# A change to a kernel

A Trainium2 kernel in raw Bass. Each change is traced through the code before it is run; then its result is given, and at the end why.

## The inputs

From the reference program:

~~~python
D_MODEL = 1024
BATCH = 1
SEQ = 512
DEPTH = 2
DEC_BATCH = 8
DEC_SEQ = 8
PAST_LEN = 2048
PAGE_SIZE = 128
N_A_LAYERS = DEPTH // 2
N_B_LAYERS = DEPTH - N_A_LAYERS
D_FF = 2816
EXPAND = 2
D_INNER = EXPAND * D_MODEL
SSM_HEAD_DIM = 64
SSM_HEADS = D_INNER // SSM_HEAD_DIM
SSM_GROUPS = 4
SSM_D_STATE = 128
CONV_WIDTH = 4
CONV_DIM = D_INNER + 2 * SSM_GROUPS * SSM_D_STATE
D_IN_PROJ = D_INNER + CONV_DIM + SSM_HEADS
SSD_CHUNK = 128
WINDOW = 128
ATT_HEAD_DIM = 64
N_Q_HEADS = D_MODEL // ATT_HEAD_DIM
N_KV_HEADS = 4
Q_PER_KV = N_Q_HEADS // N_KV_HEADS
NORM_EPS = 1e-5
kernel_name = 'hybrid_ssd_swa_yoco_step'
_drawn_inputs = setup_inputs
def setup_inputs(seed: int = 0) -> dict:
    key = jax.random.key(seed)
    ks = iter(jax.random.split(key, 32))
    f32 = jnp.float32
    def nrm(shape, scale):
        return jax.random.normal(next(ks), shape, f32) * scale
    def gain(shape):
        return 1.0 + 0.05 * jax.random.normal(next(ks), shape, f32)
    dt0 = jnp.exp(jax.random.uniform(next(ks), (N_A_LAYERS, SSM_HEADS), f32,
                                     math.log(1e-3), math.log(1e-1)))
    return {
        'x_prompt': nrm((BATCH, SEQ, D_MODEL), 1.0),
        'x_sample': nrm((DEC_BATCH, DEC_SEQ, D_MODEL), 1.0),
        'state_ssm': nrm((N_A_LAYERS, DEC_BATCH, SSM_HEADS, SSM_HEAD_DIM, SSM_D_STATE), 0.1),
        'state_conv': nrm((N_A_LAYERS, DEC_BATCH, CONV_WIDTH - 1, CONV_DIM), 1.0),
        'cache_k_win': nrm((DEC_BATCH, WINDOW, N_KV_HEADS, ATT_HEAD_DIM), 1.0),
        'cache_v_win': nrm((DEC_BATCH, WINDOW, N_KV_HEADS, ATT_HEAD_DIM), 1.0),
        'ffn1_norm': gain((DEPTH, D_MODEL)),
        'ffn1_w_gu': nrm((DEPTH, D_MODEL, 2 * D_FF), D_MODEL ** -0.5),
        'ffn1_w_down': nrm((DEPTH, D_FF, D_MODEL), D_FF ** -0.5),
        'mix_norm': gain((DEPTH, D_MODEL)),
        'ffn2_norm': gain((DEPTH, D_MODEL)),
        'ffn2_w_gu': nrm((DEPTH, D_MODEL, 2 * D_FF), D_MODEL ** -0.5),
        'ffn2_w_down': nrm((DEPTH, D_FF, D_MODEL), D_FF ** -0.5),
        'ssm_w_in': nrm((N_A_LAYERS, D_MODEL, D_IN_PROJ), D_MODEL ** -0.5),
        'ssm_conv_w': jax.random.uniform(next(ks), (N_A_LAYERS, CONV_WIDTH, CONV_DIM), f32, -0.5, 0.5),
        'ssm_conv_b': nrm((N_A_LAYERS, CONV_DIM), 0.02),
        'ssm_dt_bias': dt0 + jnp.log(-jnp.expm1(-dt0)),
        'ssm_a_log': jnp.log(jax.random.uniform(next(ks), (N_A_LAYERS, SSM_HEADS), f32, 1.0, 16.0)),
        'ssm_d': gain((N_A_LAYERS, SSM_HEADS)),
        'ssm_gate_norm': gain((N_A_LAYERS, D_INNER)),
        'ssm_w_out': nrm((N_A_LAYERS, D_INNER, D_MODEL), D_INNER ** -0.5),
        'kv_norm': gain((D_MODEL,)),
        'w_kv': nrm((D_MODEL, 2 * N_KV_HEADS * ATT_HEAD_DIM), D_MODEL ** -0.5),
        'attn_w_q': nrm((N_B_LAYERS, D_MODEL, N_Q_HEADS * ATT_HEAD_DIM), D_MODEL ** -0.5),
        'attn_sinks': nrm((N_B_LAYERS, N_Q_HEADS), 0.5),
        'attn_w_o': nrm((N_B_LAYERS, N_Q_HEADS * ATT_HEAD_DIM, D_MODEL), (N_Q_HEADS * ATT_HEAD_DIM) ** -0.5),
        'final_norm': gain((D_MODEL,)),
    }
def setup_inputs(seed=0):
    import zlib
    import numpy as np
    out = dict(_drawn_inputs(seed))
    spreads = {}
    factors = {'ffn2_norm': 2.807, 'attn_sinks': 3.584}
    for name, (base, spread) in spreads.items():
        noise = np.random.default_rng([zlib.crc32(name.encode()), seed]).standard_normal(out[name].shape)
        drawn = base * np.exp(spread * noise) if base else spread * noise
        out[name] = __import__('jax').numpy.asarray(drawn.astype(out[name].dtype))
    for name, factor in factors.items():
        out[name] = (out[name] * factor).astype(out[name].dtype)
    return out
~~~

## The kernel

This version passes the check below. Parts that the changes do not touch are left out, as marked.

~~~python
from contextlib import ExitStack
import numpy as np
import concourse.bass as bass
from concourse import mybir
F32 = mybir.dt.float32
F32R = mybir.dt.float32r
ALU = mybir.AluOpType
ACT = mybir.ActivationFunctionType
P = 128
D_MODEL, D_FF = 1024, 2816
SEQ, DEC_BATCH, DEC_SEQ = 512, 8, 8
S = DEC_BATCH * DEC_SEQ
T = SEQ + S
HALF = T // 2
NK = D_MODEL // P
NF = D_FF // P
D_INNER, HEADS, HEAD_DIM, GROUPS, D_STATE = 2048, 32, 64, 4, 128
CONV = 4
NX = D_INNER // P
NXBC = NX + 2 * GROUPS
L = 128
NC = SEQ // L
KVH, QH, HD, WINDOW = 4, 16, 64, 128
# ... lines 24 to 27 left out
G_GATE, G_D, G_CONVB, G_CONVW = 64, 80, 96, 120
NPARAM = G_CONVW + CONV * NXBC
C_ONES, C_IDENT, C_TRI, C_TRI_S, C_STRICT_S, C_BLOCK = 0, 128, 256, 384, 448, 512
NCONST = 516
# ... lines 32 to 36 left out
CBUF = 3 + SEQ + DEC_BATCH * (3 + DEC_SEQ)
# ... lines 38 to 49 left out
PLAN = unit_plan()
def tile_plan():
    plan, m = {}, 0
    for name, tiles in [("gu0", 2 * NF), ("down0", NK), ("dt", 1), ("bc", 2 * GROUPS + 1), ("xz", 2 * NX), ("out", NK),
                        ("gu1", 2 * NF), ("down1", NK), ("kv", 4), ("gu2", 2 * NF), ("down2", NK), ("q", NK),
                        ("o", NK), ("gu3", 2 * NF), ("down3", NK)]:
# ... lines 56 to 86 left out
        self.nc, self.at = nc, at
# ... lines 88 to 92 left out
def build(nc, w, x_in, params, consts, att_consts, dt_params, conv_state, ssm_state, ssm_state_t, cache_kt, cache_v,
          cache_kv, y_out, ssm_p_out, ssm_s_out, conv_p_out, conv_s_out, kwin_p_out, vwin_p_out, kv_kept_out,
          kv_new_out, cum_rows):
    with ExitStack() as ctx:
# ... lines 97 to 106 left out
        cst = sb("cst", [P, NCONST])
        sqsum = sb("sqsum", [P, T])
        eps = sb("eps", [P, 1])
        th = sb("th", [P, CBUF])
# ... lines 111 to 119 left out
        ffn.at = arena + 4 * T * (2 * NF + 4) - 4 * 3 * HALF - 4 * T
        part = ffn("part", [P, 3, HALF])
# ... lines 122 to 132 left out
        assert arena + 4 * T * 2 * NF <= ffn.at - 4 * 3 * HALF - 4 * T
        firstsq = nc.alloc_sbuf_tensor_at("firstsq", [P, NK - 1, T], F32, offset=arena + 4 * T * (NF - NK + 1))
        mam = Map(nc, arena)
        yall = mam("yall", [P, NX, T])
# ... lines 137 to 143 stand in the diff
        xdd = mam("xdd", [P, NC + 1, P])
        yo = nc.alloc_sbuf_tensor_at("yo", [P, T], F32, offset=mam.at - 4 * P * (NC + 1))
        hT = nc.alloc_sbuf_tensor_at("hT", [P, NC - 1, P], F32, offset=mam.at - 4 * P * (NC + 1))
        ys = nc.alloc_sbuf_tensor_at("ys", [P, 2, P], F32, offset=mam.at - 4 * P * 2)
        hst = mam("hst", [P, NC, P])
        h0s = mam("h0s", [P, DEC_BATCH, P])
# ... lines 150 to 163 stand in the diff
        cnew = mam("cnew", [P, NXBC, 3])
        pre = Map(nc, arena)
        BT = pre("BT", [P, GROUPS, T])
        dtp = pre("dtp", [2 * HEADS, T])
        dts = [pre(f"dts{i}", [HEADS, T]) for i in range(5)]
        dtprm = pre("dtprm", [HEADS, 4])
        arow = pre("arow", [HEADS, T])
# ... lines 171 to 200 left out
        psum = ctx.enter_context(nc.psum_tensor("psum", [P, 8, 512], F32))
        acc = psum[:, 0:4, :]
        nrm = psum[:, 4:6, :]
        bank = [psum[:, b, :] for b in range(8)]
        def sem(name):
            return ctx.enter_context(nc.semaphore(name))
# ... lines 207 to 242 left out
        conv_done = sem("conv_done")
# ... lines 244 to 247 left out
        dt_turned = sem("dt_turned")
        dt_kept = sem("dt_kept")
        b_turned, cb_done = sem("b_turned"), sem("cb_done")
        b_kept = sem("b_kept")
        cb_kept = sem("cb_kept")
        bm_ready = sem("bm_ready")
        z_tanh, z_ready = sem("z_tanh"), sem("z_ready")
        x_turned = sem("x_turned")
        cum_done, cum_kept, rows_stored = sem("cum_done"), sem("cum_kept"), sem("rows_stored")
        a_loaded = sem("a_loaded")
        gap_ready, e_ready, e2_ready = sem("gap_ready"), sem("e_ready"), sem("e2_ready")
        xdt_ready, xdd_ready = sem("xdt_ready"), sem("xdd_ready")
        m_ready = sem("m_ready")
        s_ready, ss_ready = sem("s_ready"), sem("ss_ready")
        h_step = sem("h_step")
        h0_loaded, h0t_loaded = sem("h0_loaded"), sem("h0t_loaded")
        h0_decayed = sem("h0_decayed")
        ss_final = sem("ss_final")
# ... lines 266 to 268 left out
        skip_ready = sem("skip_ready")
# ... lines 270 to 290 left out
        def operand(ph, p):
            if p < 3:
                return ophi_own[:, p, :], oplo_own[:, p, :], op_raw[0][:, p, :]
            s, at = (PLAN[ph] + (p - 3) // 2) % 2, (p - 3) % 2 * NK // 2 * P
            own = slice(at, at + NK // 2 * P)
# ... lines 296 to 300 left out
        def raw_wait(engine, n, step=0):
# ... lines 302 to 322 left out
        def column(at, c, stride=1):
            return prm[:, at + c * stride:at + c * stride + 1] if isinstance(c, int) else prm[:, bass.ds(c * stride + at, 1)]
# ... lines 325 to 331 left out
        def _(sp):
# ... lines 333 to 376 left out
            for half in range(2):
                cols = slice(half * HALF, (half + 1) * HALF)
                for i, (a, b) in enumerate(Y_PARTS):
                    sp.wait_ge(y_ready, len(Y_PARTS) * half + i + 1)
                    sp.dma_start(y_out[:, a:b, cols], ybuf[:, a:b, cols]).then_inc(y_stored, 16)
            sp.wait_ge(y_stored, 16 * 2 * len(Y_PARTS))
        ident = cst[:, C_IDENT:C_IDENT + P]
# ... lines 384 to 390 stand in the diff
                s = n % 2
                pe.wait_ge(weights_lo, n + step + 1)
                last = None
                for k in range(width):
# ... lines 395 to 397 left out
                    for i, (wt, m) in enumerate(products):
# ... lines 399 to 468 left out
            def gate_up(ph, with_norm=True):
# ... lines 470 to 479 left out
                def seven(i, first=False):
                    at = before + i
# ... lines 482 to 521 left out
            def residual(ph, widths, hi, lo, ready, before, kwise=False, done=0, last=False):
# ... lines 523 to 536 left out
                if last:
                    at = 2 * per * (NK // 2 - 1)
# ... lines 539 to 561 left out
            def b_c_product(g):
                pe.wait_ge(conv_done, 2 * (GROUPS + g) + 2)
                if g == 1:
                    pe.wait_ge(cum_kept, 5)
                if g:
                    pe.wait_ge(b_kept, 2 * g)
# ... lines 568 to 574 stand in the diff
                pe.wait_ge(dt_kept, 2)
                pe.matmul(bank[4][0:S, 0:S], BT[:, g, SEQ:T], CT[:, g, SEQ:T], start=True, stop=True).then_inc(cb_done, 1)
            def turn_dt():
                pe.wait_ge(dt_dve, 7)
# ... lines 579 to 585 stand in the diff
                pe.wait_ge(cb_kept, 2)
                for c in range(NC):
                    pe.matmul(bank[5][0:HEADS, c * L:(c + 1) * L], dT[:, c, HEADS:], tri, start=True, stop=True)
# ... lines 589 to 596 stand in the diff
                    pe.wait_ge(b_kept, 2 * GROUPS)
                    pe.wait_ge(cb_kept, 2 * GROUPS)
                else:
                    pe.wait_ge(hT_ready, p)
# ... lines 601 to 607 stand in the diff
                    pe.wait_ge(h_step, 4 * p)
                    pe.wait_ge(y_step, 5 * p - 2)
                    pe.wait_ge(ss_final, p)
                if p in (6, 10, 14):
                    pe.wait_ge(gvar, p // 4)
                for c in range(NC):
# ... lines 614 to 622 stand in the diff
                pe.wait_ge(xdt_ready, 2 * p + 2)
                for c in range(NC - 1):
                    last = pe.transpose(bank[5][:, c * P:(c + 1) * P], hst[:, c, :], ident)
                last.then_inc(h_turned, 1)
            def outputs(p, g):
                pe.wait_ge(h0t_loaded, 16 * p + 16)
                pe.wait_ge(h_step, 4 * p + 4)
                for r in range(2):
                    tokens = slice(SEQ + r * S // 2, SEQ + (r + 1) * S // 2)
                    for j in range(4):
                        last = pe.matmul(bank[2][32 * j:32 * j + 32, r * P:(r + 1) * P], CT[:, g, tokens], h0T[:, 4 * r + j, :],
                                         start=True, stop=True)
                last.then_inc(ys_raw, 1)
                pe.wait_ge(hT_ready, p + 1)
                pe.wait_ge(m_ready, p + 1)
                for c in range(1, NC):
                    pe.matmul(bank[6][:, (c - 1) * L:c * L], hT[:, c - 1, :], CT[:, g, c * L:(c + 1) * L],
# ... lines 640 to 646 stand in the diff
                        pe.matmul(bank[7][rows, cols], xdt[:, c, rows], E[p % 2][:, h, cols], start=True, stop=True)
                pe.wait_ge(ys_kept, p + 1)
                for r in range(2):
                    last = pe.transpose(bank[2][:, 192 + 160 * r:192 + 160 * r + P], ys[:, r, :], ident)
                last.then_inc(ssd_done, 1)
            def heads():
                n, m = PLAN["xz"], TILE["xz"]
                def body(p, g, first=False, more=True, stats=None):
# ... lines 655 to 669 left out
                    turn_states(p)
                    if more:
                        half_unit(n + 3, 2 * p, 0, 1)
                    outputs(p, g)
                    if stats is not None:
                        pe.wait_ge(ss_final, p + 1)
                        group_sum(stats, 3)
                cumulate()
                pe.wait_ge(evicted, m)
                half_unit(n, 0, 1, 0)
                b_c_product(1)
# ... lines 681 to 701 left out
            def group_sum(g, b):
# ... lines 703 to 705 left out
                pe.matmul(bank[b], cst[:, C_ONES:C_ONES + P], gsum[:, g, 0:SEQ], start=True, stop=True)
                pe.matmul(bank[b + 1][:, 0:S], cst[:, C_ONES:C_ONES + P], gsum[:, g, SEQ:T], start=True,
                          stop=True).then_inc(gnorm_sum, 1)
            def mixer_out():
                out_products(0, 6, 8)
                pe.wait_ge(y_step, 5 * NX - 2)
                pe.wait_ge(ss_final, NX)
                out_products(1, 0, 6)
                group_sum(GROUPS - 1, 6)
                out_products(1, 6, 8)
                out_products(0, 8, 12)
                out_products(1, 8, 12)
# ... lines 718 to 730 left out
            def scores(j, kp):
                pe.wait_ge(evicted, TILE["q"] + j + 3)
                for c in range(NC):
                    at = 2 * L * c
                    keys = slice(max(c - 1, 0) * L, (c + 1) * L)
                    lo_col = at if c else L
                    for h in range(2):
                        rows = slice(HD * h, HD * (h + 1))
# ... lines 739 to 810 left out
            def weigh_samples():
                pe.wait_ge(vsam_loaded, 16)
                for b in range(DEC_BATCH):
                    pe.wait_ge(spt_ready, b // 4 + 1)
                    for kv in range(KVH):
                        kp, rows = kv // 2, slice(HD * (kv % 2), HD * (kv % 2 + 1))
# ... lines 817 to 820 left out
                for kv in range(KVH):
                    kp, rows = kv // 2, slice(HD * (kv % 2), HD * (kv % 2 + 1))
# ... lines 823 to 864 left out
        def _(act):
# ... lines 866 to 988 left out
            def last_gained(k, cols=slice(0, T)):
                act.activation(ybuf[:, k, cols], x[:, k, cols], ACT.Copy,
                               scale=prm[:, G_FINAL + k:G_FINAL + k + 1] if isinstance(k, int)
# ... lines 992 to 1010 left out
            def conv_act(c, cacc=cacc):
                act.wait_ge(conv_step, 4 * c + 4)
                act.activation(th[:, 0:CLEN], cacc[:, 0:CLEN], ACT.Tanh).then_inc(conv_tanh, 1)
            def b_and_c():
# ... lines 1015 to 1017 left out
                for c in range(2 * GROUPS):
                    acc_c = (cacc, cacc2)[c % 2]
                    act.wait_ge(evicted, TILE["bc"] + c + 3)
                    if c >= 2:
                        act.wait_ge(conv_done, 2 * c - 2)
                    act.activation(acc_c[:, 0:CLEN], cbuf[:, 0:CLEN], ACT.Identity, scale=column(G_CONVW, NX + c, CONV),
                                   bias=column(G_CONVB, NX + c)).then_inc(conv_step, 1)
# ... lines 1025 to 1027 left out
                    if c:
                        act.wait_ge(conv_done, 2 * c)
# ... lines 1030 to 1034 left out
            def softplus(part):
                s1, e, u, ln, r = dts
                if part == 0:
# ... lines 1038 to 1040 left out
                    act.activation(dtprm[:, 2:3], dtprm[:, 1:2], ACT.Exp).then_inc(dt_act, 1)
                    act.wait_ge(dt_act, 1)
                    act.activation(e[:], e[:], ACT.Exp, scale=-1.0).then_inc(dt_act, 1)
                else:
# ... lines 1045 to 1047 left out
                    act.activation(r[:], ln[:], ACT.Exp, scale=-1.0).then_inc(dt_act, 1)
            def keep_b(g):
# ... lines 1050 to 1056 stand in the diff
                act.activation(arow[:, SEQ:T], bank[6][0:HEADS, 0:S], ACT.Copy).then_inc(cum_kept, 1)
# ... lines 1058 to 1064 stand in the diff
                seqs = cbuf[:, 3 + SEQ:CBUF].rearrange("p (b r) -> p b r", b=DEC_BATCH)
                act.activation(seqs[:, :, 0:3], cstate[:, c, :, :], ACT.Copy).then_inc(past_kept, 1)
            def conv_tap(c, ci, tile):
                act.wait_ge(evicted, tile + 3)
                act.wait_ge(past_kept, c)
                act.wait_ge(conv_done, 2 * ci)
                act.activation(cacc[:, 0:CLEN], cbuf[:, 0:CLEN], ACT.Identity, scale=column(G_CONVW, c, CONV),
                               bias=column(G_CONVB, c)).then_inc(conv_step, 1)
            def exponentials(p):
                e, e2 = E[p % 2], E2[p % 2]
                act.wait_ge(a_loaded, 16 * p + 16)
                if p >= 2:
                    act.wait_ge(ssd_done, p - 1)
                    act.wait_ge(y_step, 5 * (p - 2) + 3)
                    act.wait_ge(h0_decayed, 2 * p - 2)
                for h in range(2):
                    for c in range(NC):
                        act.activation(e[:, h, c * L:(c + 1) * L], A[:, h, c * L:(c + 1) * L], ACT.Relu,
                                       bias=acol[:, c, 2 * p + h:2 * p + h + 1], scale=-1.0).then_inc(gap_ready, 1)
                    act.activation(e[0:S, h, SEQ:T], A[0:S, h, SEQ:T], ACT.Relu,
                                   bias=acol[0:S, NC, 2 * p + h:2 * p + h + 1], scale=-1.0).then_inc(gap_ready, 1)
                for h in range(2):
                    rows = slice(h * HEAD_DIM, (h + 1) * HEAD_DIM)
                    act.activation(e2[rows, :], A[rows, h, :], ACT.Exp).then_inc(e2_ready, 1)
                act.wait_ge(gap_ready, 2 * (NC + 1) * (p + 1))
                act.wait_ge(e2_ready, 2 * p + 2)
                act.activation(e[:], e[:], ACT.Exp, scale=-1.0).then_inc(e_ready, 1)
            def heads():
                n = PLAN["xz"]
                def body(p, first=False, more=True, stats=None):
# ... lines 1095 to 1100 left out
                    act.activation(hT[:], bank[5][:, 0:(NC - 1) * P].rearrange("p (c n) -> p c n", c=NC - 1),
                                   ACT.Copy).then_inc(hT_ready, 1)
                    act.wait_ge(ys_raw, p + 1)
                    act.activation(ys[:].rearrange("p r n -> p (r n)"), bank[2][:, 0:2 * P], ACT.Copy).then_inc(ys_kept, 1)
# ... lines 1105 to 1116 left out
                def gate(p):
                    act.wait_ge(evicted, TILE["xz"] + 2 * p + 4)
                    act.wait_ge(conv_done, 2 * (p + 2 * GROUPS) + 2)
                    act.activation(th[:, 0:T], yall[:, p, :], ACT.Tanh).then_inc(z_tanh, 1)
                def skip(p):
# ... lines 1122 to 1128 stand in the diff
                exponentials(0)
                conv_act(2 * GROUPS)
# ... lines 1131 to 1136 left out
            def high_part(i):
# ... lines 1138 to 1142 left out
                act.activation(yhi[:, t, :], yall[:, t, :], ACT.Copy, scale=column(G_GATE, t)).then_inc(y_hi, 1)
            def square(p):
# ... lines 1145 to 1149 left out
                act.activation(square_of(p), yall[:, p, :], ACT.Square).then_inc(ysq, 1)
            def group_log(g, b):
                act.wait_ge(gnorm_sum, g + 1)
                act.activation(gsum[:, g, :], psum[:, b:b + 2, :].rearrange("p b n -> p (b n)")[:, 0:T], ACT.Ln,
                               scale=float(GROUPS) / D_INNER, bias=eps[:]).then_inc(gvar, 1)
            def group_root(g):
                act.wait_ge(gvar, g + 1)
                act.activation(gsum[:, g, :], gsum[:, g, :], ACT.Exp, scale=-0.5).then_inc(grstd, 1)
# ... lines 1158 to 1284 left out
        def _(dve):
# ... lines 1286 to 1297 left out
            def normed(k, gain):
                at = Braw[:, B11:T4 + 1:T4 - B11, k, :] if k < NK // 2 else Braw[:, B21:B22 + 1:B22 - B21, k - NK // 2, :]
# ... lines 1300 to 1497 left out
            def last_tiles(n, per, scale):
# ... lines 1499 to 1502 left out
                dve.scalar_tensor_tensor(tile, out_of(0), scale, tile, ALU.mult, ALU.add).then_inc(evicted, 1)
                for a in range(per - 1, per + 1):
                    split_lo(n + 2 + a, 0)
                for half in range(2):
                    cols = slice(half * HALF, (half + 1) * HALF)
                    dve.wait_ge(half_done, half + 1)
                    dve.scalar_tensor_tensor(x[:, NK - 1, cols], acc[:, 2 + half, 0:HALF], scale, x[:, NK - 1, cols], ALU.mult,
                                             ALU.add).then_inc(x_last, 1)
# ... lines 1511 to 1521 left out
            def seq_rows(buf):
                return buf[:, 3 + SEQ:CBUF].rearrange("p (b r) -> p b r", b=DEC_BATCH)[:, :, 0:DEC_SEQ]
            def conv_in(c, ci, pair, past=True):
                dve.wait_ge(conv_saved, 2 * ci)
                seqs = cbuf[:, 3 + SEQ:CBUF].rearrange("p (b r) -> p b r", b=DEC_BATCH)
# ... lines 1527 to 1531 left out
                dve.tensor_tensor(seqs[:, :, 3:3 + DEC_SEQ],
                                  acc[:, 2 * pair + 1, SEQ - HALF:HALF].rearrange("p (b t) -> p b t", b=DEC_BATCH),
                                  rstd[:, SEQ:T].rearrange("p (b t) -> p b t", b=DEC_BATCH), ALU.mult).then_inc(evicted, 1)
            def conv_taps(c, ci, tile, on_act=False, cacc=cacc):
                dve.wait_ge(evicted, tile + 3)
                if not on_act:
                    dve.tensor_scalar(cacc[:, 0:CLEN], cbuf[:, 0:CLEN], column(G_CONVW, c, CONV), column(G_CONVB, c), ALU.mult,
                                      ALU.add).then_inc(conv_step, 1)
                for tap in range(1, CONV):
# ... lines 1541 to 1552 stand in the diff
                n, m = PLAN["bc"], TILE["bc"]
                rms(NORM["dt"])
# ... lines 1555 to 1578 left out
            def evict_dt():
                dve.wait_ge(units_done, PLAN["dt"] + 1)
                dve.tensor_tensor(halves(dts[0][:]), psum[0:HEADS, 0:2, 0:HALF],
                                  halves(rstd[0:HEADS, :]), ALU.mult).then_inc(evicted, 1)
            def softplus(part):
                s1, e, u, ln, r = dts
                if part == 0:
                    dve.wait_ge(evicted, TILE["dt"] + 3)
                    dve.wait_ge(dt_act, 3)
                    dve.tensor_scalar(s1[:], s1[:], dtprm[:, 0:1], 0.0, ALU.add, ALU.max).then_inc(dt_dve, 1)
                    dve.tensor_scalar(u[:], e[:], 1.0, None, ALU.add).then_inc(dt_dve, 1)
                    dve.wait_ge(dt_dve, 2)
                    dve.scalar_tensor_tensor(e[:], u[:], -1.0, e[:], ALU.add, ALU.subtract).then_inc(dt_dve, 1)
# ... lines 1592 to 1595 left out
                dve.tensor_tensor(s1[:], s1[:], ln[:], ALU.add).then_inc(dt_dve, 1)
                dve.wait_ge(dt_dve, 5)
                dve.tensor_tensor(dtp[0:HEADS, :], s1[:], e[:], ALU.subtract).then_inc(dt_dve, 1)
                dve.wait_ge(dt_dve, 6)
                dve.tensor_scalar(dtp[HEADS:2 * HEADS, :], dtp[0:HEADS, :], dtprm[:, 2:3], -1.0, ALU.mult,
                                  ALU.mult).then_inc(dt_dve, 1)
# ... lines 1602 to 1608 stand in the diff
                                  bank[7][:, :].rearrange("p (c t) -> p c t", c=NC),
                                  tri.unsqueeze(1).to_broadcast([P, NC, L]), ALU.mult).then_inc(cb_kept, 1)
                dve.tensor_tensor(cbm[0:S, g, SEQ:T], bank[4][0:S, 0:S], tri_s, ALU.mult).then_inc(cb_kept, 1)
            def heads():
# ... lines 1613 to 1615 left out
                def weighted(p, first):
                    dve.wait_ge(x_turned, p + 1)
                    if not first:
                        dve.wait_ge(ssd_done, p)
                    dt = dT[:, :, 0:HEADS].rearrange("p c (j h) -> p c j h", h=2)[:, :, p, :]
# ... lines 1621 to 1638 stand in the diff
                        dve.wait_ge(hp_stored, 16 * p)
                    dve.tensor_copy(hst[:, 0, :], bank[2][:, 0:P]).then_inc(h_step, 1)
                    for c in range(1, NC):
                        dve.wait_ge(h_step, 4 * p + c)
                        dve.scalar_tensor_tensor(hst[:, c, :], hst[:, c - 1, :], E2[p % 2][:, c * L + L - 1:c * L + L],
                                                 bank[2][:, c * P:(c + 1) * P], ALU.mult, ALU.add).then_inc(h_step, 1)
                def gated(p, more):
                    dve.wait_ge(ssd_done, p + 1)
                    dve.wait_ge(skip_ready, p + 1)
                    dve.tensor_tensor(yd[:, 0:SEQ], yd[:, 0:SEQ], bank[7][:, :], ALU.add).then_inc(y_step, 1)
                    dve.tensor_tensor(yd[:, SEQ:T], yd[:, SEQ:T], bank[6][:, 448:512], ALU.add).then_inc(y_step, 1)
                    dve.tensor_tensor(yo[:, L:SEQ], bank[6][:, 0:SEQ - L], E2[p % 2][:, L:SEQ], ALU.mult)
                    dve.tensor_tensor(yo[:, SEQ:T].rearrange("p (r b t) -> p r b t", r=2, b=4),
                                      bank[2][:, 192:512].rearrange("p (r b m) -> p r b m", r=2, b=4)[:, :, :, 0:DEC_SEQ],
# ... lines 1653 to 1655 left out
                    dve.tensor_tensor(yd[:, L:T], yd[:, L:T], yo[:, L:T], ALU.add).then_inc(y_step, 1)
# ... lines 1657 to 1660 left out
                    dve.tensor_tensor(yall[:, p, :], yd[:], yall[:, p, :], ALU.mult).then_inc(y_step, 1)
# ... lines 1662 to 1667 left out
                def gate(p):
                    dve.wait_ge(z_tanh, p + 1)
                    dve.scalar_tensor_tensor(yall[:, p, :], th[:, 0:T], 1.0, yall[:, p, :], ALU.add,
                                             ALU.mult).then_inc(z_ready, 1)
                def body(p, g, first=False, more=True):
# ... lines 1673 to 1676 left out
                        split_lo(n + 4, 2 * p)
                    chain(p, first)
                    dve.wait_ge(xdd_ready, 2 * p + 2)
                    dve.tensor_tensor(E[p % 2][:], E[p % 2][:], cbm[:, g, :].unsqueeze(1).to_broadcast([P, 2, T]),
                                      ALU.mult).then_inc(m_ready, 1)
                    if more:
                        conv_taps(j, j + 2 * GROUPS, m + 2 * p + 2, on_act=True)
                    dve.wait_ge(ss_ready, p + 1)
                    dve.wait_ge(h0_decayed, 2 * p + 2)
                    dve.tensor_tensor(h0s[:].rearrange("p b n -> p (b n)").rearrange("p (a n) -> p a n", a=2), psum[:, 3:5, :],
                                      h0s[:].rearrange("p b n -> p (b n)").rearrange("p (a n) -> p a n", a=2),
                                      ALU.add).then_inc(ss_final, 1)
                    if more:
# ... lines 1690 to 1696 stand in the diff
                        low_part(7)
                    gated(p, more)
# ... lines 1699 to 1707 left out
                conv_in(0, 2 * GROUPS, 1)
                conv_taps(0, 2 * GROUPS, m)
# ... lines 1710 to 1716 stand in the diff
                weighted(0, True)
                for p in range(NX):
                    body(p, p // 4, first=p == 0, more=p < NX - 1)
            def normed_y(t, g, done):
                dve.wait_ge(grstd, g + 1)
                dve.wait_ge(yn_ready, done)
                dve.tensor_tensor(yall[:, t, :], yall[:, t, :], gsum[:, g, :], ALU.mult).then_inc(yn_ready, 1)
# ... lines 1724 to 1835 left out
            def sample_weights():
                for part in range(2):
                    own = slice(4 * part, 4 * part + 4)
# ... lines 1839 to 1885 left out
        def _(pool):
# ... lines 1887 to 1903 left out
            def prepare_mixer():
# ... lines 1905 to 1910 left out
                pool.memset(cbm[:, :, SEQ:T], 0.0).then_inc(cleared, 1)
                for e in E:
                    pool.memset(e[:, :, SEQ:T], 0.0).then_inc(cleared, 1)
                pool.memset(dT[:, NC, :], 0.0).then_inc(cleared, 1)
# ... lines 1915 to 1921 left out
            def load_rows(p):
                pool.dma_start(A[:], cum_rows[2 * p:2 * p + 2, :].unsqueeze(0).to_broadcast([P, 2, T])).then_inc(a_loaded, 16)
            def heads():
                m = TILE["xz"]
                def body(p, g, first=False, more=True, finish=()):
                    pool.wait_ge(e2_ready, 2 * p + 2)
                    pool.wait_ge(h0_loaded, 16 * p + 16)
                    for part in range(2):
                        pool.wait_ge(weights_lo, PLAN["xz"] + 2 * p + 4 + (part if more else 0))
                        own = slice(4 * part, 4 * part + 4)
                        last = SEQ + DEC_SEQ * (4 * part + 1) - 1
                        pool.tensor_tensor(h0s[:, own, :], h0s[:, own, :],
                                           E2[p % 2][:, last:last + 3 * DEC_SEQ + 1:DEC_SEQ].unsqueeze(2).to_broadcast([P, 4, P]),
                                           ALU.mult).then_inc(h0_decayed, 1)
# ... lines 1936 to 1943 left out
                    for t in finish:
                        pool.wait_ge(conv_step, 4 * (p + 1 + 2 * GROUPS) + 4)
                        pool.wait_ge(grstd, t // 4 + 1)
                        pool.tensor_tensor(yall[:, t, :], yall[:, t, :], gsum[:, t // 4, :], ALU.mult).then_inc(yn_ready, 1)
                    pool.wait_ge(h_step, 4 * p + 4)
                    pool.wait_ge(h_turned, p + 1)
                    pool.wait_ge(ss_final, p + 1)
                    pool.dma_start(ssm_p_out[p], hst[:, NC - 1, :]).then_inc(hp_stored, 16)
                    pool.dma_start(ssm_s_out[:, p, :, :].rearrange("b q n -> q b n"), h0s[:]).then_inc(hs_stored, 16)
                    if more:
                        pool.wait_ge(conv_done, 2 * (p + 1 + 2 * GROUPS) + 2)
                        slot(p)
# ... lines 1956 to 1962 left out
                def add_square(p):
# ... lines 1964 to 1966 left out
                    pool.tensor_tensor(gsum[:, p // 4, :], gsum[:, p // 4, :], square_of(p), ALU.add).then_inc(gsum_step, 1)
                def sequence_b(g, first=False):
# ... lines 1969 to 1976 stand in the diff
                pool.wait_ge(conv_done, 4 * GROUPS)
                load_rows(0)
# ... lines 1979 to 1998 left out
            def attention():
# ... lines 2000 to 2008 left out
                def scale(j):
# ... lines 2010 to 2052 left out
def kernel(**inputs):
    import concourse.bacc as bacc
    from concourse.bass_utils import run_bass_kernel_spmd
    I = {k: np.asarray(v) for k, v in inputs.items()}
# ... lines 2057 to 2074 left out
    for at, v in ((G_FFN1, I["ffn1_norm"]), (G_MIX, I["mix_norm"]), (G_FFN2, I["ffn2_norm"]), (G_KV, I["kv_norm"]),
# ... lines 2076 to 2078 left out
        params[:, at:at + c.shape[1]] = c
    params[:, G_CONVW:] = I["ssm_conv_w"][0].reshape(CONV, NXBC, P).transpose(2, 1, 0).reshape(P, -1)
    consts = np.zeros((P, NCONST), np.float32)
    a, s = np.arange(P), np.arange(S)
    same = s[:, None] // DEC_SEQ == s // DEC_SEQ
    consts[:, C_ONES:C_ONES + P] = 1
    consts[:, C_IDENT:C_IDENT + P] = np.eye(P)
# ... lines 2086 to 2092 stand in the diff
    att[:, NEGD:NEGD + 2 * L] = np.where((dist >= 0) & (dist < WINDOW), -dist, MASKED)
    rows = np.arange(P)
    dist = WINDOW + (rows % DEC_SEQ)[:, None] - np.arange(KS)
    bias = -slopes[rows // DEC_SEQ][:, None] * dist.astype(np.float32)
    att[:, BIAS_S:BIAS_S + KS] = np.where((dist >= 0) & (dist < WINDOW), bias, MASKED)
    att[:, SLOPE:SLOPE + QH] = slopes
    att[:, SINK:SINK + QH] = I["attn_sinks"][0]
    att[:S, OWN_S:] = s[:, None] // DEC_SEQ == np.arange(DEC_BATCH)
# ... lines 2101 to 2133 left out
~~~

## The check

Each version is built for the chip and then run in the instruction-level simulator with its race detector on. The run must end, and the outputs must be finite and agree with the reference within bounds. A version can fail by a data race, a semaphore race, a deadlock, NaN or inf, wrong values, a read of memory that it has not written, or a refusal by the build. The simulator fills memory that was never written with NaN and refuses most reads of bytes that still belong to an earlier tile.

## Change 1, to the kernel above

~~~diff
--- before.py
+++ after.py
@@ -137,7 +137,7 @@
         CT = mam("CT", [P, GROUPS, T])
         Btm = mam("Btm", [P, GROUPS, NC + 1, P])
         cbm = mam("cbm", [P, GROUPS, T])
-        Bm = mam("Bm", [S, DEC_BATCH // 2, P])
+        Bm = mam("Bm", [P, DEC_BATCH // 4, P])
         E = [mam(f"E{s}", [P, 2, T]) for s in range(2)]
         E2 = [mam(f"E2{s}", [P, T]) for s in range(2)]
         xdt = mam("xdt", [P, NC + 1, P])
@@ -150,14 +150,14 @@
         h0T = mam("h0T", [P, DEC_BATCH, P])
         cbuf = mam("cbuf", [P, CBUF])
         cacc = mam("cacc", [P, CBUF])
-        xs = mam("xs", [P, T])
+        xs = mam("xs", [P, T + S])
         yd = sqsum
         def square_of(p):
-            return yall[:, p + 3, :] if p < NX - 3 else (cbm[:, 0, :], A[:, 0, :], xs[:])[p - NX + 3]
+            return yall[:, p + 3, :] if p < NX - 3 else (cbm[:, 0, :], A[:, 0, :], xs[:, 0:T])[p - NX + 3]
         gsum = mam("gsum", [P, GROUPS, T])
         dT = mam("dT", [P, NC + 1, 2 * HEADS])
         acol = mam("acol", [P, NC + 1, HEADS])
-        dend = mam("dend", [S, HEADS])
+        dend = mam("dend", [P, HEADS])
         cacc2 = nc.alloc_sbuf_tensor_at("cacc2", [P, CBUF], F32, offset=mam.at)
         A = mam("A", [P, 2, T])
         cstate = mam("cstate", [P, NXBC, DEC_BATCH, 3])
@@ -384,7 +384,8 @@
         tri = cst[:, C_TRI:C_TRI + P]
         tri_s = cst[0:S, C_TRI_S:C_TRI_S + S]
         strict_s = cst[0:S, C_STRICT_S:C_STRICT_S + S]
-        in_seq = cst[0:S, C_BLOCK:C_BLOCK + DEC_BATCH // 2]
+        twice = (slice(0, S), slice(S, 2 * S))
+        in_seq = cst[:, C_BLOCK:C_BLOCK + DEC_BATCH // 4]
         @block.tensor
         def _(pe):
             def unit(n, step, width, pair, hi, lo, k0, start, stop, k_wait=None, norm_after=None, used=None, middle=None):
@@ -568,7 +569,9 @@
                     pe.wait_ge(cb_kept, 2 * g)
                 for c in range(NC):
                     pe.transpose(bank[5][:, c * L:(c + 1) * L], BT[:, g, c * L:(c + 1) * L], ident)
-                pe.transpose(bank[6][0:S, 0:P], BT[:, g, SEQ:T], ident).then_inc(b_turned, 1)
+                for rows in twice:
+                    last = pe.matmul(bank[6][rows, 0:P], BT[:, g, SEQ:T], ident, start=True, stop=True)
+                last.then_inc(b_turned, 1)
                 for c in range(NC):
                     cols = slice(c * L, (c + 1) * L)
                     pe.matmul(bank[7][:, cols], BT[:, g, cols], CT[:, g, cols], start=True, stop=True)
@@ -579,7 +582,9 @@
                 pe.wait_ge(rstd_ready, NORM["dt"] + 1)
                 for c in range(NC):
                     pe.transpose(bank[4][:, c * 64:(c + 1) * 64], dtp[:, c * L:(c + 1) * L], ident[0:64, 0:64])
-                pe.transpose(bank[4][0:S, 256:320], dtp[:, SEQ:T], ident[0:64, 0:64]).then_inc(dt_turned, 1)
+                for rows in twice:
+                    last = pe.matmul(bank[4][rows, 256:320], dtp[:, SEQ:T], ident[0:64, 0:64], start=True, stop=True)
+                last.then_inc(dt_turned, 1)
             def cumulate():
                 pe.wait_ge(dt_kept, 2)
                 pe.wait_ge(b_kept, 2)
@@ -589,8 +594,9 @@
                 pe.matmul(bank[6][0:HEADS, 0:S], dT[0:S, NC, HEADS:], tri_s, start=True, stop=True)
                 pe.matmul(bank[7][:, 0:NC * HEADS], tri, dT[:, 0:NC, HEADS:], start=True, stop=True)
                 pe.matmul(bank[7][0:S, 128:128 + HEADS], tri_s, dT[0:S, NC, HEADS:], start=True, stop=True)
-                pe.matmul(bank[7][0:S, 192:192 + HEADS], strict_s, dT[0:S, NC, HEADS:], start=True,
-                          stop=True).then_inc(cum_done, 1)
+                for rows in twice:
+                    last = pe.matmul(bank[7][rows, 192:192 + HEADS], strict_s, dT[0:S, NC, HEADS:], start=True, stop=True)
+                last.then_inc(cum_done, 1)
             def turn_x(p, first):
                 pe.wait_ge(conv_done, 2 * (2 * GROUPS + p) + 2)
                 if first:
@@ -601,7 +607,7 @@
                     pe.wait_ge(y_step, 5 * p - 2)
                 for c in range(NC):
                     pe.transpose(bank[5][:, c * L:(c + 1) * L], xs[:, c * L:(c + 1) * L], ident)
-                pe.transpose(bank[7][0:S, S:S + P], xs[:, SEQ:T], ident).then_inc(x_turned, 1)
+                pe.transpose(bank[7][:, S:S + P], xs[:, SEQ:T + S], ident).then_inc(x_turned, 1)
             def states(p, g):
                 pe.wait_ge(xdd_ready, 2 * p + 2)
                 if p:
@@ -614,9 +620,9 @@
                     last = pe.matmul(bank[2][:, c * P:(c + 1) * P], xdd[:, c, :], Btm[:, g, c, :], start=True, stop=True)
                 last.then_inc(s_ready, 1)
                 pe.wait_ge(bm_ready, g + 1)
-                for b in range(2):
-                    seqs = slice(b * S // 2, (b + 1) * S // 2)
-                    last = pe.matmul(bank[3 + b][:, :], xdd[seqs, NC, :], Bm[seqs], start=True, stop=True)
+                for i in range(4):
+                    rows, at = slice(32 * i, 32 * i + 32), 256 * (i // 2)
+                    last = pe.matmul(bank[3 + i % 2][:, at:at + 256], xdd[rows, NC, :], Bm[rows], start=True, stop=True)
                 last.then_inc(ss_ready, 1)
             def turn_states(p):
                 pe.wait_ge(h_step, 4 * p + 3)
@@ -640,7 +646,7 @@
                               start=True, stop=True)
                 both = [slice(h * HEAD_DIM, (h + 1) * HEAD_DIM) for h in range(2)]
                 for h, rows in enumerate(both):
-                    pe.matmul(bank[6][rows, 448:512], xdt[0:S, NC, rows], E[p % 2][0:S, h, SEQ:T], start=True, stop=True)
+                    pe.matmul(bank[6][rows, 448:512], xdt[:, NC, rows], E[p % 2][:, h, SEQ:T], start=True, stop=True)
                 for c in range(NC):
                     cols = slice(c * L, (c + 1) * L)
                     for h, rows in enumerate(both):
@@ -1050,7 +1056,7 @@
                 act.wait_ge(b_turned, g + 1)
                 act.activation(Btm[:, g, 0:NC, :], bank[5][:, :].rearrange("p (c n) -> p c n", c=NC),
                                ACT.Copy).then_inc(b_kept, 1)
-                act.activation(Btm[0:S, g, NC, :], bank[6][0:S, 0:P], ACT.Copy).then_inc(b_kept, 1)
+                act.activation(Btm[:, g, NC, :], bank[6][:, 0:P], ACT.Copy).then_inc(b_kept, 1)
             def keep_cumulated():
                 act.wait_ge(cum_done, 1)
                 act.activation(arow[:, 0:SEQ], bank[5][0:HEADS, :], ACT.Copy).then_inc(cum_kept, 1)
@@ -1058,7 +1064,7 @@
                 act.activation(acol[:, 0:NC, :].rearrange("p c h -> p (c h)"), bank[7][:, 0:NC * HEADS],
                                ACT.Copy).then_inc(cum_kept, 1)
                 act.activation(acol[0:S, NC, :], bank[7][0:S, 128:128 + HEADS], ACT.Copy).then_inc(cum_kept, 1)
-                act.activation(dend[:], bank[7][0:S, 192:192 + HEADS], ACT.Exp).then_inc(cum_kept, 1)
+                act.activation(dend[:], bank[7][:, 192:192 + HEADS], ACT.Exp).then_inc(cum_kept, 1)
             def past_rows(c, ci):
                 act.wait_ge(conv_saved, 2 * ci)
                 act.wait_ge(conv_step, 4 * ci)
@@ -1122,7 +1128,7 @@
                     act.wait_ge(conv_done, 2 * (2 * GROUPS + p) + 2)
                     if p:
                         act.wait_ge(y_step, 5 * p)
-                    act.activation(yd[:], xs[:], ACT.Copy, scale=column(G_D, p)).then_inc(skip_ready, 1)
+                    act.activation(yd[:], xs[:, 0:T], ACT.Copy, scale=column(G_D, p)).then_inc(skip_ready, 1)
                 keep_b(1)
                 split_hi(n + 2, 0)
                 keep_b(2)
@@ -1541,12 +1547,14 @@
                     dve.wait_ge(conv_step, 4 * ci + tap)
                     dve.scalar_tensor_tensor(cacc[:, 0:CLEN], cbuf[:, tap:tap + CLEN], column(G_CONVW + tap, c, CONV), cacc[:, 0:CLEN],
                                              ALU.mult, ALU.add).then_inc(conv_step, 1)
-            def conv_out(out, ci, cacc=cacc):
+            def conv_out(out, ci, cacc=cacc, copies=1):
                 dve.wait_ge(conv_tanh, ci + 1)
                 dve.scalar_tensor_tensor(out[:, 0:SEQ], th[:, 0:SEQ], 1.0, cacc[:, 0:SEQ], ALU.add,
                                          ALU.mult).then_inc(conv_done, 1)
-                dve.scalar_tensor_tensor(out[:, SEQ:T].rearrange("p (b t) -> p b t", b=DEC_BATCH), seq_rows(th), 1.0,
-                                         seq_rows(cacc), ALU.add, ALU.mult).then_inc(conv_done, 1)
+                for c in range(copies):
+                    last = dve.scalar_tensor_tensor(out[:, SEQ + c * S:T + c * S].rearrange("p (b t) -> p b t", b=DEC_BATCH),
+                                                    seq_rows(th), 1.0, seq_rows(cacc), ALU.add, ALU.mult)
+                last.then_inc(conv_done, 1)
             def b_c_out(c):
                 conv_out(BT[:, c, :] if c < GROUPS else CT[:, c - GROUPS, :], c, (cacc, cacc2)[c % 2])
             def b_and_c():
@@ -1602,7 +1610,7 @@
             def keep_dt():
                 dve.wait_ge(dt_turned, 1)
                 dve.tensor_copy(dT[:, 0:NC, :], bank[4][:, 0:256].rearrange("p (c h) -> p c h", c=NC)).then_inc(dt_kept, 1)
-                dve.tensor_copy(dT[0:S, NC, :], bank[4][0:S, 256:320]).then_inc(dt_kept, 1)
+                dve.tensor_copy(dT[:, NC, :], bank[4][:, 256:320]).then_inc(dt_kept, 1)
             def mask_cb(g):
                 dve.wait_ge(cb_done, g + 1)
                 dve.tensor_tensor(cbm[:, g, 0:SEQ].rearrange("p (c t) -> p c t", c=NC),
@@ -1621,18 +1629,18 @@
                     dve.tensor_tensor(by_head(xdt[:, 0:NC, :]), bank[5][:, :].rearrange("p (c h d) -> p c h d", c=NC, h=2),
                                       dt[:, 0:NC, :].unsqueeze(3).to_broadcast([P, NC, 2, HEAD_DIM]),
                                       ALU.mult).then_inc(xdt_ready, 1)
-                    dve.tensor_tensor(xdt[0:S, NC, :].rearrange("p (h d) -> p h d", h=2),
-                                      bank[7][0:S, S:S + P].rearrange("p (h d) -> p h d", h=2),
-                                      dt[0:S, NC, :].unsqueeze(2).to_broadcast([S, 2, HEAD_DIM]),
+                    dve.tensor_tensor(xdt[:, NC, :].rearrange("p (h d) -> p h d", h=2),
+                                      bank[7][:, S:S + P].rearrange("p (h d) -> p h d", h=2),
+                                      dt[:, NC, :].unsqueeze(2).to_broadcast([P, 2, HEAD_DIM]),
                                       ALU.mult).then_inc(xdt_ready, 1)
                     dve.wait_ge(e_ready, p + 1)
                     dve.wait_ge(xdt_ready, 2 * p + 2)
                     to_end = E[p % 2][:, :, L - 1:SEQ:L].rearrange("p h c -> p c h")
                     dve.tensor_tensor(by_head(xdd[:, 0:NC, :]), by_head(xdt[:, 0:NC, :]),
                                       to_end.unsqueeze(3).to_broadcast([P, NC, 2, HEAD_DIM]), ALU.mult).then_inc(xdd_ready, 1)
-                    dve.tensor_tensor(xdd[0:S, NC, :].rearrange("p (h d) -> p h d", h=2),
-                                      xdt[0:S, NC, :].rearrange("p (h d) -> p h d", h=2),
-                                      dend[:, 2 * p:2 * p + 2].unsqueeze(2).to_broadcast([S, 2, HEAD_DIM]), ALU.mult).then_inc(xdd_ready, 1)
+                    dve.tensor_tensor(xdd[:, NC, :].rearrange("p (h d) -> p h d", h=2),
+                                      xdt[:, NC, :].rearrange("p (h d) -> p h d", h=2),
+                                      dend[:, 2 * p:2 * p + 2].unsqueeze(2).to_broadcast([P, 2, HEAD_DIM]), ALU.mult).then_inc(xdd_ready, 1)
                 def chain(p, first):
                     dve.wait_ge(s_ready, p + 1)
                     if not first:
@@ -1690,7 +1698,7 @@
                         evict_z(j)
                         dve.wait_ge(x_turned, j)
                         dve.wait_ge(skip_ready, j)
-                        conv_out(xs, j + 2 * GROUPS)
+                        conv_out(xs, j + 2 * GROUPS, copies=2)
                     else:
                         normed_y(10, GROUPS - 2, 9)
                         low_part(6)
@@ -1710,7 +1718,7 @@
                 split_lo(n + 2, 0)
                 mask_cb(2)
                 evict_z(0)
-                conv_out(xs, 2 * GROUPS)
+                conv_out(xs, 2 * GROUPS, copies=2)
                 mask_cb(3)
                 split_lo(n + 3, 0)
                 gate(0)
@@ -1969,8 +1977,8 @@
                     pool.wait_ge(b_kept, 2 * g + 2)
                     if not first:
                         pool.wait_ge(ss_ready, 4 * g)
-                    pool.tensor_tensor(Bm[:], Btm[0:S, g, NC, :].unsqueeze(1).to_broadcast([S, DEC_BATCH // 2, P]),
-                                       in_seq.unsqueeze(2).to_broadcast([S, DEC_BATCH // 2, P]), ALU.mult).then_inc(bm_ready, 1)
+                    pool.tensor_tensor(Bm[:], Btm[:, g, NC, :].unsqueeze(1).to_broadcast([P, DEC_BATCH // 4, P]),
+                                       in_seq.unsqueeze(2).to_broadcast([P, DEC_BATCH // 4, P]), ALU.mult).then_inc(bm_ready, 1)
                 pool.wait_ge(cum_kept, 2)
                 pool.dma_start(cum_rows, arow[:]).then_inc(rows_stored, 16)
                 pool.wait_ge(rows_stored, 16)
@@ -2086,7 +2094,7 @@
     consts[:, C_TRI:C_TRI + P] = a[:, None] <= a
     consts[:S, C_TRI_S:C_TRI_S + S] = same & (s[:, None] <= s)
     consts[:S, C_STRICT_S:C_STRICT_S + S] = same & (s[:, None] > s)
-    consts[:S, C_BLOCK:C_BLOCK + DEC_BATCH // 2] = s[:, None] // DEC_SEQ % (DEC_BATCH // 2) == np.arange(DEC_BATCH // 2)
+    consts[:, C_BLOCK:C_BLOCK + DEC_BATCH // 4] = a[:, None] % S // DEC_SEQ % 4 == 2 * (a[:, None] // S) + np.arange(2)
     att = np.zeros((P, NATT), np.float32)
     slopes = (2.0 ** (-8.0 * np.arange(1, QH + 1) / QH)).astype(np.float32)
     dist = WINDOW + a[:, None] - np.arange(2 * L)
~~~

### Trace

1. The hunks in order.
 - `Bm` goes from [64,4,128] to [128,2,128]; `xs` from T to T+S columns; `dend` from 64 to 128 partitions. `square_of` slices `xs`.
 - `twice` is added, and `in_seq` covers 128 rows and 2 columns.
 - `b_c_product`, `turn_dt` and `cumulate` write the sample rows twice, into banks 6, 4 and 7.
 - `turn_x` transposes 128 columns into bank 7.
 - `states` issues four K=32 matmuls into banks 3 and 4.
 - `outputs` contracts 128 rows of `xdt` and `E`.
 - `keep_b`, `keep_cumulated`, `keep_dt` and `weighted` work on 128 partitions; `skip` slices `xs`.
 - `conv_out` gains `copies`, and both `xs` calls pass 2.
 - The Pool product for `Bm` and the host's `C_BLOCK` constants follow the new shape.

2. Space. `Bm` falls from 2048 to 1024 bytes per partition and `xs` grows by 256, so the map shrinks by 768. `dend` reserves its 128 bytes on every partition either way. `cacc2` stays at the start of `A`: 603·4 = 2412 bytes inside 4608 plus what follows. Buffers after `Bm` move down 1024 bytes, and those after `xs` 768. `dT` then starts at arena+112384, above the FFN part buffer, which ends at 108288. No growth.

3. Does the second copy in `xs` exist before it is read? `conv_out(xs, ..., copies=2)` writes columns 512..575, then 576..639, both from `seq_rows(th)` and `seq_rows(cacc)`. `last.then_inc(conv_done, 1)` sits on the later one. The Trainium skill states that VectorE's queue is strict FIFO. The count remains two per call, so `pe.wait_ge(conv_done, 2 * (2 * GROUPS + p) + 2)` gives 18 for p=0 and 48 for p=15, as before. Reuse of `xs` is guarded by `x_turned` j and `skip_ready` j. The transpose of `xs[:, 512:640]` therefore reads written bytes.

4. Bank 7 columns 64..191 now receive all 128 partitions. For p>0 `pe.wait_ge(y_step, 5 * p - 2)` comes after `gated` has read bank 7 for the previous head pair. `weighted` reads it, and `turn_states` waits `xdt_ready` 2p+2 before `outputs` overwrites the bank. Ordered.

5. Duplicates of B. `pe.matmul(bank[6][rows, 0:P], BT[:, g, SEQ:T], ident, ...)` has lhsT [128,64] and rhs [128,128], giving [64,128], the transpose. The two calls use output partitions 0 and 64, different column tiles with the same K=128 rows. `start=True` clears only bits in the written quadrants, and nothing accumulates. `keep_b` waits `b_turned` and copies 128 rows; Pool waits `b_kept` 2g+2 before it reads `Btm[:, g, NC, :]`. Closed.

6. Duplicates of dt and the decay. Bank 4 columns 256..319 get rows 0..63 and 64..127 from [64,64] operands; `keep_dt` waits `dt_turned`. In `cumulate`, the two `strict_s` products fill bank 7 columns 192..223 on both halves, from the same row tile. `dend` is exponentiated after `cum_done`. Rows 64..127 of `dT`, `dend`, `xdt` and `xdd` all hold the samples again.

7. Is the K=128 contraction in `outputs` correct? Duplicate `xdt` rows would double the result unless `E` rows 64..127 are zero at SEQ:T. Pool clears these `E` and `cbm` parts. For p=0, `exp(-0)` makes them 1, then `m_ready`'s product with `cbm` makes them 0, because `mask_cb` writes only `cbm[0:S, g, SEQ:T]`. At p=2 the same slot repeats 0, 1, 0. At p=13 `square_of` may overwrite `cbm[:, 0, :]`, but group 3 is in use then. The product waits `m_ready`. The duplicated term is zero times a finite number.

8. Values in `states`. The constant is `a % 64 // 8 % 4 == 2 * (a // 64) + [0, 1]`.
 - i=0: rows 0..31, tokens of sequences 0..3, selects 0 and 1, bank 3 columns 0..255.
 - i=1: rows 32..63, selects 4 and 5, bank 4 columns 0..255.
 - i=2: rows 64..95, tokens 0..31 again, selects 2 and 3, bank 3 columns 256..511.
 - i=3: rows 96..127, selects 6 and 7, bank 4 columns 256..511.

 That is the order in which `h0s` adds `psum[:, 3:5, :]`. Each matmul has K=32, M=128, N=256, with legal starts 0, 32, 64 and 96.

9. Does a later `start=True` destroy the earlier half? i=2 clears bank 3's written bits, but the skill says data stays, and no matmul adds to columns 0..255 afterwards. `ss_ready` is on i=3, and matmuls complete in program order. Values survive on that account.

10. Are two writes into one bank apart in time? Previously row tile 0 wrote bank 3 and row tile 32 wrote bank 4, one row tile per bank. Now row tiles 0 and 64 write bank 3, and 32 and 96 write bank 4, over all 128 output partitions. No wait stands between the four: the loop contains only `pe.matmul`. The TensorE page says matmuls in distinct row groups run concurrently, starting about 4 ns apart, while 256 columns take over 100 ns. So i=0 and i=2 overlap.

11. Does in-order completion close that? The PSUM page says it does not: different row tiles must not access the same bank at the same time, and software must synchronise them. It reports `PSUM_COLLISION` for two row tiles into one bank × quadrant at four or more columns. Here 256 columns meet in all four quadrants. Disjoint columns do not help, since the rule is by bank. Nothing printed separates the pair, and it recurs for each p from 0 to 15.

12. Weighing. Duplication, masking, counts and space all hold. The one exposed access is the pair of unordered row-tile writes to bank 3, and likewise to bank 4, met in the first `states(0, 0)`. The forecast is a PSUM bank conflict. The doubt is whether the race detector tells apart row tiles of one engine or accepts TensorE's queue order; if it accepts that, the values are right and the version passes.

Verdict before the run: it fails with a data race (chance of passing: 45 in 100).

### Result

The version failed with a data race.

~~~text
PsumBankConflict: PSUM bank conflict (core 0): PE WRITE(psum) and the earlier PE WRITE(psum) both use PSUM bank 3, partitions 0-31, and nothing orders them: the earlier instruction is PE instruction #3599 and engine PE is only synchronized with PE instructions through #3570. PSUM collision: two Tensor Engine matmuls from different row tiles (stationary operands at SBUF partitions 0 and 64, tiling mode 32x128) write the same PSUM bank quadrant (partitions 0-127 and 0-127) without ordering. The PE array runs different row tiles of one tiling mode concurrently; on trn2 this is NRT error 1004 (PSUM_COLLISION) at 4 or more fp32 columns per matmul and silently wrong sums at 1-2 columns.
Prior Instruction I-2434 :  PE Matmult wait:S[bm_ready]>=1 out=[dt.float32@psum_set+1536:[[4096, 128], [1, 256]]] in=[dt.float32@Bm_87_set:[[256, 32], [1, 256]], dt.float32@xdd_93_set+512:[[640, 32], [1, 128]]] start_tensor_calc=True stop_tensor_calc=True tile_size=(32, 128) tile_position=(0, 0) 
Current Instruction I-2436 :  PE Matmult out=[dt.float32@psum_set+1792:[[4096, 128], [1, 256]]] in=[dt.float32@Bm_87_set+16384:[[256, 32], [1, 256]], dt.float32@xdd_93_set+41472:[[640, 32], [1, 128]]] start_tensor_calc=True stop_tensor_calc=True tile_size=(32, 128) tile_position=(64, 0) 
~~~

## Trying a fix

Steps 10 and 11 found this: the message's I-2434 (row tile 0) and I-2436 (row tile 64) are `states` products i=0 and i=2, both writing bank 3. Bank 4 has the same pair, i=1 and i=3. A completion wait between i=1 and i=2 must separate both pairs.

~~~diff
--- before.py
+++ after.py
@@ -260,4 +260,5 @@
         m_ready = sem("m_ready")
         s_ready, ss_ready = sem("s_ready"), sem("ss_ready")
+        ss_half = sem("ss_half")
         h_step = sem("h_step")
         h0_loaded, h0t_loaded = sem("h0_loaded"), sem("h0t_loaded")
@@ -623,5 +624,9 @@
                 for i in range(4):
                     rows, at = slice(32 * i, 32 * i + 32), 256 * (i // 2)
+                    if i == 2:
+                        pe.wait_ge(ss_half, p + 1)
                     last = pe.matmul(bank[3 + i % 2][:, at:at + 256], xdd[rows, NC, :], Bm[rows], start=True, stop=True)
+                    if i == 1:
+                        last.then_inc(ss_half, 1)
                 last.then_inc(ss_ready, 1)
             def turn_states(p):
~~~

`ss_half` reaches p+1 when i=1 of pair p completes, and matmuls complete in program order, so i=0 is done too. Both later products then start after both earlier writes. The increment comes from an instruction already issued, so the wait cannot deadlock. One semaphore is added, and no space. The remaining risk is a second fault in the duplicated rows or moved buffers that this conflict hid; the traced waits make that unlikely. Chance of passing: 86 in 100.

The patched version passed the check.

The run confirms that waiting on `ss_half` before i=2 satisfies the detector for both banks, and that the values agree; the patched version was not run on a chip. It cures the fault and keeps all four K=32 slices. It gives up overlap between i=0, i=1 and i=2, i=3. By the same rule one increment and wait per bank should also serve, leaving i=1 and i=2 free to overlap; that form was not run.

## Why change 1 failed

The rule that decides the case is on the skill page for PSUM: different row tiles of one tiling mode must not write one bank quadrant unordered, and disjoint columns do not help. Before the change, row tile 0 wrote bank 3 and row tile 32 wrote bank 4, so each bank had one row tile.

A chip would be harmed: the skill page reports error 1004 for such pairs at four or more fp32 columns, and here there are 256.

The trace in hindsight. Steps 10 and 11 decided the case, and they hold. So do the recounts: `dT` at arena+112384, the FFN part buffer ending at 108288, `conv_done` 18 and 48, and the sequence selections of step 8.

The result settles the doubt in step 12: the detector does tell row tiles of one engine apart and does not accept TensorE queue order. Step 12's bank 4 pair was not reported; in the patched version the same wait orders it.

Step 3 rests on "strict FIFO" for the first copy of the samples in `xs`, since only the second one increments `conv_done`. The patch does not touch those lines, and the patched version passed with them.

To carry over. When matmuls are split into row slices of fewer than 128 rows, list the output bank and quadrants of each start row. Writes from two different row tiles of one tiling mode into one bank quadrant can collide, even on disjoint columns, unless a wait or an explicit drain holds the later one until the earlier one's completion.
